# A change to a kernel

A Trainium2 kernel in Tile for eight cores. Each change is traced through the code before it is run; then its result is given, and at the end why.

## The inputs

From the reference program:

~~~python
D_MODEL = 1024
BATCH = 1
SEQ = 1024
DEPTH = 2
CTX_LEN = 256
GRID_W = 64
N_MIXERS = 2
N_ATTN_LAYERS = (DEPTH + N_MIXERS - 1) // N_MIXERS
N_CMLP_LAYERS = DEPTH // N_MIXERS
DA_HEADS = 8
DA_QK_DIM = 64
DA_V_DIM = 2 * DA_QK_DIM
Q_BLOCK = 128
ROPE_BASE = 10000.0
ROPE_AXIS_DIM = DA_QK_DIM // 2
QKV_WIDTH = 2 * DA_HEADS * DA_QK_DIM * 2 + DA_HEADS * DA_V_DIM
CHUNK = 128
CM_WIDTH = D_MODEL
CM_GROUPS = 8
CM_GROUP_DIM = CM_WIDTH // CM_GROUPS
FFN_HIDDEN = ((math.ceil(8 * D_MODEL / 3) + 255) // 256) * 256
N_MOD = 6
EPS = 1e-6
kernel_name = 'hybrid_diffattn_chunkmlp_dit'
_drawn_inputs = setup_float32
def setup_float32(seed: int = 0) -> dict:
    key = jax.random.key(0)
    ks = jax.random.split(key, 26)
    nrm = jax.random.normal
    f32 = jnp.float32
    D, NA, NB, F = D_MODEL, N_ATTN_LAYERS, N_CMLP_LAYERS, FFN_HIDDEN
    return {
        'x': nrm(ks[0], (BATCH, SEQ, D), f32),
        'c': nrm(ks[1], (BATCH, D), f32),
        'ctx': nrm(ks[2], (BATCH, CTX_LEN, D), f32),
        'c_ctx': nrm(ks[3], (D,), f32),
        'w_ada': nrm(ks[4], (DEPTH, D, N_MOD * D), f32) * (0.5 * D ** -0.5),
        'b_ada': nrm(ks[5], (DEPTH, N_MOD * D), f32) * 0.01,
        'g_mix_pre': 1.0 + 0.05 * nrm(ks[6], (DEPTH, D), f32),
        'g_mix_post': 1.0 + 0.05 * nrm(ks[7], (DEPTH, D), f32),
        'g_ffn_pre': 1.0 + 0.05 * nrm(ks[8], (DEPTH, D), f32),
        'g_ffn_post': 1.0 + 0.05 * nrm(ks[9], (DEPTH, D), f32),
        'w_qkv': nrm(ks[10], (NA, D, QKV_WIDTH), f32) * D ** -0.5,
        'w_attn_out': nrm(ks[11], (NA, DA_HEADS * DA_V_DIM, D), f32) * (DA_HEADS * DA_V_DIM) ** -0.5,
        'lam_q1': 0.1 * nrm(ks[12], (NA, DA_QK_DIM), f32),
        'lam_k1': 0.1 * nrm(ks[13], (NA, DA_QK_DIM), f32),
        'lam_q2': 0.1 * nrm(ks[14], (NA, DA_QK_DIM), f32),
        'lam_k2': 0.1 * nrm(ks[15], (NA, DA_QK_DIM), f32),
        'g_subln': 1.0 + 0.05 * nrm(ks[16], (NA, DA_V_DIM), f32),
        'w_uv': nrm(ks[17], (NB, D, 2 * CM_WIDTH), f32) * D ** -0.5,
        'b_uv': 0.02 * nrm(ks[18], (NB, 2 * CM_WIDTH), f32),
        'g_sgu': 1.0 + 0.05 * nrm(ks[19], (NB, CM_WIDTH), f32),
        'b_sgu': 0.02 * nrm(ks[20], (NB, CM_WIDTH), f32),
        'w_spatial': nrm(ks[21], (NB, CM_GROUPS, CHUNK, CHUNK), f32) * (0.5 * CHUNK ** -0.5),
        'b_spatial': 1.0 + 0.1 * nrm(ks[22], (NB, CM_GROUPS, CHUNK), f32),
        'w_cmlp_out': nrm(ks[23], (NB, CM_WIDTH, D), f32) * CM_WIDTH ** -0.5,
        'w_ffn_in': nrm(ks[24], (DEPTH, D, 2 * F), f32) * D ** -0.5,
        'w_ffn_out': nrm(ks[25], (DEPTH, F, D), f32) * F ** -0.5,
    }
def setup_float32(seed=0):
    import zlib
    import numpy as np
    out = dict(_drawn_inputs(seed))
    spreads = {}
    factors = {'g_mix_pre': 3.172,
     'g_mix_post': 2.764,
     'g_ffn_post': 2.798,
     'lam_q1': 5.112,
     'lam_q2': 64.0,
     'lam_k2': 4.638,
     'g_subln': 3.326,
     'b_uv': 8.0,
     'g_sgu': 8.0,
     'b_sgu': 46.956,
     'b_spatial': 4.602}
    for name, (base, spread) in spreads.items():
        noise = np.random.default_rng([zlib.crc32(name.encode()), seed]).standard_normal(out[name].shape)
        drawn = base * np.exp(spread * noise) if base else spread * noise
        out[name] = __import__('jax').numpy.asarray(drawn.astype(out[name].dtype))
    for name, factor in factors.items():
        out[name] = (out[name] * factor).astype(out[name].dtype)
    return out
def setup_inputs():
    return {k: jnp.asarray(v).astype(jnp.bfloat16) for k, v in setup_float32(0).items()}
~~~

## The kernel

This version passes the check below.

~~~python
import math
from contextlib import ExitStack
import ml_dtypes
import numpy as np
import concourse.bass as bass
from concourse import mybir
from concourse.replica_groups import get_cc_xor_peer_info
F32 = mybir.dt.float32
BF = mybir.dt.bfloat16
ALU = mybir.AluOpType
ACTF = mybir.ActivationFunctionType
AX = mybir.AxisListType
D = 1024
NT = 1024
NC = 256
NK = NT + NC
FH = 2816
EPS = 1e-6
GROUPS = [list(range(8))]
def input_shard_spec():
    return {}
def _rope_tables():
    inv = 10000.0 ** (-np.arange(0, 32, 2, dtype=np.float64) / 32)
    tab = np.ones((64, 2, 80))
    for half, off, n in ((0, 0, 16), (1, 16, 64)):
        ang = np.arange(n)[None, :] * inv[:, None]
        for part in (0, 1):
            r = half * 32 + part * 16
            tab[r:r + 16, 0, off:off + n] = np.cos(ang)
            tab[r:r + 16, 1, off:off + n] = np.sin(ang) * (-1 if part == 0 else 1)
    tab = np.concatenate([tab, tab], 0).astype(np.float32).reshape(128, 160)
    perm = np.zeros((128, 128), np.float32)
    for m in range(128):
        k = m + 16 if (m % 32) < 16 else m - 16
        perm[k, m] = 1.0
    return tab, perm
def kernel(tc, ins, outs):
    nc = tc.nc
    ins = {k: v[tuple(slice(None) for _ in v.shape)] for k, v in ins.items()}
    pe, act, dve, pool, sp = nc.tensor, nc.scalar, nc.vector, nc.gpsimd, nc.sync
    tab_np, perm_np = _rope_tables()
    bf = ml_dtypes.bfloat16
    tab_d = nc.inline_tensor(tab_np, name="rope_tab")
    consts_d = nc.inline_tensor(
        np.concatenate([np.eye(128, dtype=np.float32), perm_np], 1).astype(bf), name="eye_perm")
    pid = nc.sync.partition_id()
    x, ctxt = ins["x"], ins["ctx"]
    lam_init = 0.8 - 0.6 * math.exp(0.0)
    with ExitStack() as es:
        es.enter_context(tc.manual_schedule())
        cp = es.enter_context(tc.sbuf_pool(name="consts", bufs=1))
        wp = es.enter_context(tc.sbuf_pool(name="wstream", bufs=13))
        mp = es.enter_context(tc.sbuf_pool(name="main", bufs=1))
        sm = es.enter_context(tc.sbuf_pool(name="small", bufs=4))
        s1_cm = tc.sbuf_pool(name="stage1", bufs=1)
        s1 = s1_cm.__enter__()
        def chunk():
            t = wp.tile([128, 4096], BF, name="wchunk")
            return t[:]
        tab = s1.tile([128, 2, 80], F32, name="tab")
        act.dma_start(out=tab[:], in_=tab_d[:, :].rearrange("p (a b) -> p a b", b=80))
        cc = cp.tile([128, 8, 2], BF, name="cc")
        sp.dma_start(out=cc[:, :, 0], in_=ins["c"][0, :].rearrange("(p k) -> p k", k=8))
        sp.dma_start(out=cc[:, :, 1], in_=ins["c_ctx"][:].rearrange("(p k) -> p k", k=8))
        wA = chunk()[:, 0:2048].rearrange("p (k n) -> p k n", n=256)
        sp.dma_start(out=wA, in_=ins["w_ada"][0].rearrange("(p k) n -> p k n", k=8)[:, :, bass.ds(pid * 256, 256)])
        ident2 = cp.tile([128, 256], BF, name="ident2")
        sp.dma_start(out=ident2[:], in_=consts_d[:, :])
        ident = ident2[:, 0:128]
        perm = ident2[:, 128:256]
        bA = s1.tile([1, 256], BF, name="bA")
        sp.dma_start(out=bA[:], in_=ins["b_ada"][0:1, bass.ds(pid * 256, 256)])
        xt = [chunk().rearrange("p (a d) -> p a d", d=D) for _ in range(3)]
        def load_x(i):
            src = x[0, i * 128:(i + 1) * 128, :] if i < 8 else ctxt[0, (i - 8) * 128:(i - 7) * 128, :]
            return sp.dma_start(out=xt[i // 4][:, i % 4, :], in_=src)
        for i in range(4):
            load_x(i)
        wqkv = s1.tile([128, 8, 3, 128], BF, name="wqkv")
        def load_qkv(j):
            return sp.dma_start(out=wqkv[:, :, j, :], in_=ins["w_qkv"][0, :, bass.ds(pid * 128 + j * 1024, 128)].rearrange("(k p) n -> p k n", p=128))
        rows = cp.tile([64, 128], BF, name="rows")
        pool.dma_start(out=rows[0:16, :], in_=ins["g_mix_pre"].rearrange("l (k p) -> (l k) p", p=128))
        pool.dma_start(out=rows[16:32, :], in_=ins["g_ffn_pre"].rearrange("l (k p) -> (l k) p", p=128))
        pool.dma_start(out=rows[32:33, :], in_=ins["g_subln"])
        ones = cp.tile([1, 512], BF, name="ones")
        pool.memset(ones[:], 1.0)
        mhalf = cp.tile([128, 16], F32, name="mhalf")
        pool.memset(mhalf[:], -0.5)
        mone = cp.tile([128, 1], F32, name="mone")
        pool.memset(mone[:], -1.0)
        lamr = cp.tile([1, 4, 64], BF, name="lamr")
        for i, n in enumerate(("lam_q1", "lam_k1", "lam_q2", "lam_k2")):
            pool.dma_start(out=lamr[:, i, :], in_=ins[n])
        gpost = cp.tile([80, 128], BF, name="gpost")
        pool.memset(gpost[:], 0.0)
        cs_t = chunk().bitcast(F32).rearrange("p (a n) -> p a n", n=NT)
        stdc = s1.tile([128, 10, 2], BF, name="stdc")
        dve.memset(stdc[:], 0.0)
        sel = cp.tile([1, 4], BF, name="sel")
        dve.memset(sel[:], 0.0)
        dve.memset(sel[:, 0:2], 1.0)
        ones32 = cp.tile([1, 128], F32, name="ones32")
        dve.memset(ones32[:], 1.0)
        c32 = cp.tile([128, 16], F32, name="c32")
        ccf = cc[:].rearrange("p k t -> p (k t)")
        act.activation(c32[:], ccf, ACTF.Exp, scale=-1.0)
        for a in range(2):
            dve.tensor_tensor(cs_t[:, a, :].rearrange("p (i j) -> p i j", j=64),
                              tab[:, a, 0:16].unsqueeze(2).to_broadcast([128, 16, 64]),
                              tab[:, a, 16:80].unsqueeze(1).to_broadcast([128, 16, 64]), ALU.mult)
            if a == 0:
                dve.tensor_scalar(c32[:], c32[:], 1.0, None, ALU.add)
                dve.reciprocal(c32[:], c32[:])
                dve.tensor_tensor(c32[:], c32[:], ccf, ALU.mult)
                csil = cp.tile([128, 8, 4], BF, name="csil")
                c3v = c32[:].rearrange("p (k t) -> p k t", t=2)
                dve.tensor_copy(csil[:, :, 0:2], c3v)
                dve.tensor_tensor(csil[:, :, 2:4], c3v, csil[:, :, 0:2], ALU.subtract)
        cosT, sinT = cs_t[:, 0, :], cs_t[:, 1, :]
        qT = mp.tile([128, NT], BF, name="qT")
        kT = mp.tile([128, NK], BF, name="kT")
        v_sb = mp.tile([128, 10, 128], BF, name="v_sb")
        oT = mp.tile([128, 8, 128], BF, name="oT")
        oR = mp.tile([128, 8, 128], BF, name="oR")
        nlam = cp.tile([128, 1], F32, name="nlam")
        wspT = cp.tile([128, 8, 128], BF, name="wspT")
        modB = cp.tile([128, 8, 10], F32, name="modB")
        xo = mp.tile([128, D], BF, name="xo")
        wsp = cp.tile([128, 8, 128], BF, name="wsp")
        bB = cp.tile([1, 1280], BF, name="bB")
        xT = [chunk().rearrange("p (k n) -> p k n", k=8) for _ in range(3)]
        wx = s1.tile([128, 8, 3, 128], BF, name="wx")
        wc = s1.tile([128, 8, 2, 128], BF, name="wc")
        brow = s1.tile([2, 3, 128], BF, name="brow")
        ssx = s1.tile([128, 10], F32, name="ssx")
        ms = s1.tile([128, 10], F32, name="msx")
        rx = s1.tile([128, 10], F32, name="rx")
        rhl = s1.tile([128, 2, 10], BF, name="rhl")
        std2 = s1.tile([2, NK], BF, name="std2")
        cosr = s1.tile([128, NT], F32, name="cosr")
        sinr = s1.tile([128, NT], F32, name="sinr")
        rbc = s1.tile([128, NC], F32, name="rbc")
        with tc.psum_pool(name="psA", bufs=2) as pa, tc.psum_pool(name="psB", bufs=1) as pb:
            psm = pb.tile([128, 2, 4], F32, name="psmA")
            for b in range(2):
                pe.matmul(psm[:, b, :], bA[:, b * 128:(b + 1) * 128], sel[:], start=True, stop=False)
                for k in range(8):
                    pe.matmul(psm[:, b, :], wA[:, k, b * 128:(b + 1) * 128], csil[:, k, :], start=False, stop=(k == 7))
            modA = s1.tile([128, 2, 2], F32, name="modA")
            gate_inst = dve.reduce_sum(modA[:], psm[:].rearrange("p b (h t) -> p b t h", t=2), axis=AX.X)
            mcol = cp.tile([128, 16, 2], F32, name="mcol")
            mcv = mcol[:].rearrange("p (r b) t -> p r (b t)", r=8)
            with tc.collective(replica_groups=GROUPS, shared_outs=[mcol[:]], sems=1) as ccx:
                (recv,) = ccx.sems
                ccx.remote_dma_broadcast_einops(mcv, modA[:].rearrange("p b t -> p (b t)"), remote_sem=recv, repeat="R p c -> S p R c")
                ccx.wait_inc(recv, 16, acquire=[mcol[:]])
            held = [load_qkv(1), load_qkv(0)] + [load_x(i) for i in range(4, 10)] + [load_qkv(2)]
            for h_ in held[:2]:
                tc.add_manual_dep(h_.ins, gate_inst.ins.name, mybir.DependencyInfo(mybir.DependencyClass.Sync, mybir.DependencyReason.DATA), reason="broadcast first")
            sp.dma_start(out=bB[:, 0:512], in_=ins["b_ada"][0:1, bass.ds(pid * 512 + 2048, 512)])
            sp.dma_start(out=bB[:, 512:1280], in_=ins["b_ada"][1:2, bass.ds(pid * 768, 768)])
            wB = []
            for l, c0, n in ((0, pid * 512 + 2048, 512), (1, pid * 768, 512), (1, pid * 768 + 512, 256)):
                v = chunk()[:, 0:8 * n].rearrange("p (k n) -> p k n", n=n)
                sp.dma_start(out=v, in_=ins["w_ada"][l].rearrange("(p k) n -> p k n", k=8)[:, :, bass.ds(c0, n)])
                wB.append(v)
            sp.dma_start(out=xo[:], in_=x[0, bass.ds(pid * 128, 128), :])
            sp.dma_start(out=wsp[:], in_=ins["w_spatial"][0].rearrange("g p q -> p g q"))
            prow = pb.tile([128, 64], BF, name="psmA")
            pe.transpose(prow[:, 0:33], rows[0:33, :], ident[0:33, 0:33])
            gcol = cp.tile([128, 33], F32, name="gcol")
            dve.tensor_copy(gcol[:], prow[:, 0:33])
            gsub = cp.tile([128, 1], F32, name="gsub")
            dve.tensor_scalar(gsub[:], gcol[:, 32:33], 1.0 - lam_init, None, ALU.mult)
            def square(i):
                junk = s1.tile([128, D], BF, name="junk")
                act.activation(junk[:], xt[i // 4][:, i % 4, :], ACTF.Square, scale=1.0 / 32, accum_out=ssx[:, i:i + 1])
            def turn(i, eng=None):
                pt = pa.tile([128, 8, 128], BF, name="pt")
                for k in range(8):
                    pe.transpose(pt[:, k, :], xt[i // 4][:, i % 4, k * 128:(k + 1) * 128], ident)
                (act.copy if eng is act else dve.tensor_copy)(xT[i // 4][:, :, (i % 4) * 128:(i % 4) * 128 + 128], pt[:])
            def stats(c0, n):
                g = slice(c0, c0 + n)
                pool.tensor_scalar(ms[:, g], ssx[:, g], EPS, None, ALU.add)
                pool.tensor_tensor(rx[:, g], ms[:, g], mhalf[:, 0:n], ALU.pow)
            held_ps = {}
            def prep(c0, n):
                g = slice(c0, c0 + n)
                dve.tensor_tensor(stdc[:, g, c0 // 8], ms[:, g], rx[:, g], ALU.mult)
                dve.tensor_copy(rhl[:, 0, g], rx[:, g])
                dve.tensor_tensor(rhl[:, 1, g], rx[:, g], rhl[:, 0, g], ALU.subtract)
            def spread(c0, n):
                p2 = pb.tile([2, 512], F32, name="psmA")
                for i in range(n):
                    pe.matmul(p2[:, i * 128:(i + 1) * 128], stdc[:, c0 + i, :], ident, start=True, stop=True)
                pr_ = pa.tile([128, 512], F32, name="pr")
                for i in range(n):
                    for t in range(2):
                        pe.matmul(pr_[:, i * 128:(i + 1) * 128], rhl[:, t, c0 + i:c0 + i + 1].to_broadcast([128, 128]), ident, start=(t == 0), stop=(t == 1))
                act.copy(std2[:, c0 * 128:(c0 + n) * 128], p2[:, 0:n * 128])
                held_ps["r", c0] = pr_
            def tables(c0):
                pr_ = held_ps.pop(("r", c0))
                ts_ = slice(c0 * 128, (c0 + 4) * 128)
                dve.tensor_tensor(cosr[:, ts_], pr_[:], cosT[:, ts_], ALU.mult)
                dve.tensor_tensor(sinr[:, ts_], pr_[:], sinT[:, ts_], ALU.mult)
            scx = cp.tile([128, 8, 2], F32, name="scx")
            shb = cp.tile([128, 8, 2], BF, name="shb")
            def shift_rows(j0, n):
                pbr = pb.tile([2, 3, 128], F32, name="psmA")
                for k in range(8):
                    pe.matmul(pbr[:, 0:n, :], shb[:, k, :], wqkv[:, k, j0:j0 + n, :], start=(k == 0), stop=(k == 7))
                act.copy(brow[:, j0:j0 + n, :], pbr[:, 0:n, :])
            def proj(j, c, w, ks=(0, 8)):
                W_, jj = (wx, j) if c < 2 else (wc, j - 1)
                if ks[0] == 0:
                    ps = pa.tile([128, 512], F32, name="mm", bufs=3)
                    held_ps[j, c] = ps
                ps = held_ps[j, c]
                for k in range(*ks):
                    pe.matmul(ps[:, 0:w], W_[:, k, jj, :], xT[c][:, k, 0:w], start=(k == 0), stop=False)
            def shifted(j, c, w):
                ps = held_ps[j, c]
                pe.matmul(ps[:, 0:w], brow[:, j, :], std2[:, c * 512:c * 512 + w], start=False, stop=True)
                sc = 0.125 if j == 0 else 1.0
                if c < 2:
                    qs = s1.tile([128, 512], BF, name="qs", bufs=2)
                    act.activation(qs[:], ps[:], ACTF.Copy, scale=sc)
                    held_ps[j, c] = (ps, qs)
            def perm_mm(j, c):
                pr = pa.tile([128, 512], F32, name="pr")
                pe.matmul(pr[:], perm, held_ps[j, c][1][:], start=True, stop=True)
                held_ps["p", j, c] = pr
            def rope_u(j, c):
                ps, _ = held_ps.pop((j, c))
                u = s1.tile([128, 512], F32, name="u", bufs=2)
                dve.scalar_tensor_tensor(u[:], ps[:], 0.125 if j == 0 else 1.0, cosr[:, c * 512:c * 512 + 512], ALU.mult, ALU.mult)
                held_ps["u", j, c] = u
            def rope_t(j, c, dst, add_on):
                t = s1.tile([128, 512], F32, name="t", bufs=2)
                dve.tensor_tensor(t[:], held_ps.pop(("p", j, c))[:], sinr[:, c * 512:c * 512 + 512], ALU.mult)
                add_on.tensor_tensor(dst, held_ps.pop(("u", j, c))[:], t[:], ALU.add)
            def projv(pv, i0, n):
                for i in range(n):
                    W_, jj = (wx, 2) if i0 < 8 else (wc, 1)
                    o = pv[:, i * 128:(i + 1) * 128]
                    c, i_ = (i0 + i) // 4, (i0 + i) % 4
                    for k in range(8):
                        pe.matmul(o, xT[c][:, k, i_ * 128:(i_ + 1) * 128], W_[:, k, jj, :], start=(k == 0), stop=False)
                    pe.matmul(o, std2[:, (i0 + i) * 128:(i0 + i + 1) * 128], brow[:, 2, :], start=False, stop=True)
            def ev_v(pv, i0, n):
                for i in range(n):
                    act.activation(v_sb[:, i0 + i, :], pv[:, i * 128:(i + 1) * 128], ACTF.Copy, scale=rx[:, i0 + i:i0 + i + 1])
            def scale_w(eng, dst, j, t):
                for k in range(8):
                    eng(dst(k), wqkv[:, k, j, :], scx[:, k, t:t + 1])
            def dve_s(o, i, c_):
                dve.tensor_scalar(o, i, c_, None, ALU.mult)
            def act_s(o, i, c_):
                act.activation(o, i, ACTF.Copy, scale=c_)
            def pool_s(o, i, c_):
                pool.tensor_scalar(o, i, c_, None, ALU.mult)
            lp = cp.tile([1, 2, 64], F32, name="lp")
            ls = cp.tile([1, 2], F32, name="ls")
            nlam1 = cp.tile([1, 1], F32, name="nlam1")
            square(0)
            turn(0)
            square(1)
            turn(1)
            dve.tensor_tensor(lp[:, 0, :], lamr[:, 0, :], lamr[:, 1, :], ALU.mult)
            dve.tensor_tensor(lp[:, 1, :], lamr[:, 2, :], lamr[:, 3, :], ALU.mult)
            dve.reduce_sum(ls[:], lp[:], axis=AX.X)
            square(2)
            act.activation(ls[:], ls[:], ACTF.Exp)
            turn(2)
            square(3)
            dve.tensor_tensor(nlam1[:], ls[:, 1:2], ls[:, 0:1], ALU.subtract)
            dve.tensor_scalar(nlam1[:], nlam1[:], -lam_init, None, ALU.add)
            for t in range(2):
                dve.scalar_tensor_tensor(scx[:, :, t], mcol[:, 8:16, t], 1.0, gcol[:, 0:8], ALU.add, ALU.mult)
            dve.tensor_copy(shb[:], mcol[:, 0:8, :])
            turn(3)
            pl = pb.tile([128, 1], F32, name="psmA")
            pe.matmul(pl[:], ones32[:], nlam1[:], start=True, stop=True)
            scale_w(dve_s, lambda k: wx[:, k, 1, :], 1, 0)
            dve.tensor_copy(nlam[:], pl[:])
            stats(0, 4)
            scale_w(pool_s, lambda k: wc[:, k, 0, :], 1, 1)
            square(4)
            square(5)
            proj(1, 0, 512)
            prep(0, 4)
            scale_w(dve_s, lambda k: wx[:, k, 0, :], 0, 0)
            spread(0, 4)
            tables(0)
            square(6)
            turn(4)
            turn(5)
            shift_rows(0, 2)
            square(7)
            stats(4, 4)
            shifted(1, 0, 512)
            proj(0, 0, 512, (0, 4))
            square(8)
            perm_mm(1, 0)
            rope_u(1, 0)
            rope_t(1, 0, kT[:, 0:512], dve)
            proj(0, 0, 512, (4, 8))
            shifted(0, 0, 512)
            square(9)
            stats(8, 2)
            scale_w(pool_s, lambda k: wx[:, k, 2, :], 2, 0)
            prep(4, 4)
            turn(6)
            turn(7)
            prep(8, 2)
            perm_mm(0, 0)
            spread(4, 4)
            rope_u(0, 0)
            rope_t(0, 0, qT[:, 0:512], pool)
            turn(8, act)
            turn(9, act)
            tables(4)
            proj(1, 1, 512)
            spread(8, 2)
            act.copy(rbc[:], held_ps.pop(("r", 8))[:, 0:NC])
            shifted(1, 1, 512)
            proj(1, 2, 256)
            perm_mm(1, 1)
            shifted(1, 2, 256)
            rope_u(1, 1)
            rope_t(1, 1, kT[:, 512:1024], dve)
            dve.tensor_tensor(kT[:, 1024:1280], held_ps.pop((1, 2))[:, 0:256], rbc[:], ALU.mult)
            proj(0, 1, 512)
            shifted(0, 1, 512)
            shift_rows(2, 1)
            perm_mm(0, 1)
            rope_u(0, 1)
            rope_t(0, 1, qT[:, 512:1024], pool)
            scale_w(act_s, lambda k: wc[:, k, 1, :], 2, 1)
        def load_rows(w, k0, nk, n):
            v = chunk()[:, 0:nk * n].rearrange("p (k n) -> p k n", n=n)
            sp.dma_start(out=v, in_=w[k0 * 128:(k0 + nk) * 128, :].rearrange("(k p) n -> p k n", p=128))
            return v
        def load_cols(w, cols, width):
            v = chunk().rearrange("p (k n) -> p k n", n=512)
            for i, c0 in enumerate(cols):
                sp.dma_start(out=v[:, :, i * width:(i + 1) * width], in_=w[:, c0:c0 + width].rearrange("(k p) n -> p k n", p=128))
            return v
        wo = [load_rows(ins["w_attn_out"][0], 4 * i, 4, 1024) for i in range(2)]
        gsgu = cp.tile([128, D], BF, name="gsgu")
        sp.dma_start(out=gsgu[:], in_=ins["g_sgu"][0].partition_broadcast(128))
        bsgu = cp.tile([128, D], BF, name="bsgu")
        sp.dma_start(out=bsgu[:], in_=ins["b_sgu"][0].partition_broadcast(128))
        for (r0, n, l) in ((0, "g_mix_post", 0), (24, "g_ffn_post", 0), (48, "g_mix_post", 1), (72, "g_ffn_post", 1)):
            pool.dma_start(out=gpost[r0:r0 + 8, :], in_=ins[n][l].rearrange("(k p) -> k p", p=128))
        buvr = cp.tile([1, 2048], BF, name="buvr")
        pool.dma_start(out=buvr[:], in_=ins["b_uv"])
        bspr = cp.tile([1, 1024], BF, name="bspr")
        pool.dma_start(out=bspr[:], in_=ins["b_spatial"].rearrange("l g p -> l (g p)"))
        def rstd_of(ss_ap, scale):
            m = sm.tile([128, 1], F32, name="ms")
            pool.tensor_scalar(m[:], ss_ap, scale, EPS, ALU.mult, ALU.add)
            r = sm.tile([128, 1], F32, name="rstd")
            pool.tensor_tensor(r[:], m[:], mhalf[:, 0:1], ALU.pow)
            return r
        def rstd2(ss2):
            m = sm.tile([128, 1], F32, name="ms")
            dve.tensor_scalar(m[:], ss2[:, 0:1], ss2[:, 1:2], EPS, ALU.add, ALU.add)
            r = sm.tile([128, 1], F32, name="rstd")
            pool.tensor_tensor(r[:], m[:], mhalf[:, 0:1], ALU.pow)
            return r
        mB = cp.tile([128, 10], F32, name="mB")
        G = {}
        S_ = {}
        with tc.psum_pool(name="psS", bufs=2) as pss, tc.psum_pool(name="psW", bufs=2) as psw, \
                tc.sbuf_pool(name="attn", bufs=2) as ap_:
            st = [dict() for _ in range(8)]
            identL = ap_.tile([128, 128], F32, name="identL", bufs=1)
            pool.tensor_scalar(identL[:], ident, nlam[:], None, ALU.mult)
            def bank():
                return psw.tile([128, 512], F32, name="pw")
            def s_mm(q, m):
                S = pss.tile([128, 1536], F32, name="S")
                r = slice(m * 64, m * 64 + 64)
                for c0, w in ((0, 512), (512, 512), (1024, 256)):
                    pe.matmul(S[:, c0:c0 + w], qT[r, q * 128:(q + 1) * 128], kT[r, c0:c0 + w], start=True, stop=True)
                st[q]["S", m] = S
            def s_max(q, m):
                nm = sm.tile([128, 1], F32, name=f"nm{m}")
                dve.tensor_reduce(nm[:], st[q]["S", m][:, 0:NK], AX.X, ALU.max, negate=True)
                st[q]["nm", m] = nm
            def s_exp(q, m):
                pm = ap_.tile([128, NK], BF, name=f"p{m}")
                sx = sm.tile([128, 1], F32, name=f"s{m}")
                act.activation(pm[:], st[q]["S", m][:, 0:NK], ACTF.Exp, bias=st[q]["nm", m][:], accum_out=sx[:])
                st[q]["p", m], st[q]["s", m] = pm, sx
            def diag(q):
                rs = sm.tile([128, 1], F32, name="rs")
                pool.tensor_tensor(rs[:], st[q]["s", 1][:], mone[:], ALU.pow)
                dg = ap_.tile([128, 128], BF, name="dg")
                pool.tensor_scalar(dg[:], identL[:], st[q]["s", 0][:], rs[:], ALU.mult, ALU.mult)
                st[q]["dg"] = dg
            def w_mm(q, i0, n, pw):
                for i in range(n):
                    b = slice((i0 + i) * 128, (i0 + i + 1) * 128)
                    o = pw[:, i * 128:(i + 1) * 128]
                    pe.matmul(o, st[q]["p", 0][:, b], ident, start=True, stop=False)
                    pe.matmul(o, st[q]["p", 1][:, b], st[q]["dg"][:], start=False, stop=True)
                return pw
            def w_ev(q, i0, n, pw, eng):
                if "wT" not in st[q]:
                    wt_ = ap_.tile([128, 10, 128], BF, name="wT")
                    st[q]["wT"] = wt_
                eng(st[q]["wT"][:, i0:i0 + n, :].rearrange("p a b -> p (a b)"), pw[:, 0:n * 128])
            def av(q, po):
                for i in range(10):
                    pe.matmul(po[:, 0:128], st[q]["wT"][:, i, :], v_sb[:, i, :], start=(i == 0), stop=(i == 9))
            def o_copy(q, po):
                osb = ap_.tile([128, 128], F32, name="osb")
                dve.tensor_copy(osb[:], po[:, 0:128])
                st[q]["o"] = osb
            def o_sq(q):
                ss = sm.tile([128, 1], F32, name="ssa")
                junk = ap_.tile([128, 128], F32, name="junka")
                act.activation(junk[:], st[q]["o"][:], ACTF.Square, accum_out=ss[:])
                st[q]["ss"] = ss
            def o_rstd(q):
                s0 = st[q]["s", 0]
                e1 = sm.tile([128, 1], F32, name="e1")
                pool.tensor_scalar(e1[:], s0[:], s0[:], EPS, ALU.mult, ALU.mult)
                m1 = sm.tile([128, 1], F32, name="m1")
                pool.tensor_scalar(m1[:], st[q]["ss"][:], 1.0 / 128, e1[:], ALU.mult, ALU.add)
                r1 = sm.tile([128, 1], F32, name="r1")
                pool.tensor_tensor(r1[:], m1[:], mhalf[:, 0:1], ALU.pow)
                st[q]["r"] = r1
            def o_norm(q):
                on = ap_.tile([128, 128], BF, name="on")
                pool.tensor_scalar(on[:], st[q]["o"][:], st[q]["r"][:], None, ALU.mult)
                st[q]["on"] = on
            def o_turn(q, pw):
                pe.transpose(pw[:, 384:448].bitcast(BF), st[q]["on"][:], ident)
            def o_out(q, pw):
                dve.tensor_scalar(oT[:, q, :], pw[:, 384:448].bitcast(BF), gsub[:], None, ALU.mult)
            def mod_mm(n, po, off):
                o = po[:, 256 + off:260 + off]
                pe.matmul(o, bB[:, n * 128:(n + 1) * 128], sel[:], start=True, stop=False)
                for k in range(8):
                    pe.matmul(o, wB[n // 4][:, k, (n % 4) * 128:(n % 4 + 1) * 128], csil[:, k, :], start=False, stop=(k == 7))
            def mod_ev(n, po, off):
                dve.reduce_sum(mB[:, n:n + 1], po[:, 256 + off:260 + off].rearrange("p (h t) -> p t h", t=2)[:, 0:1, :], axis=AX.X)
            s_mm(0, 0)
            s_mm(0, 1)
            s_max(0, 0)
            s_max(0, 1)
            s_exp(0, 0)
            def v_part(i0, n):
                pv = bank()
                projv(pv, i0, n)
                ev_v(pv, i0, n)
            v_part(0, 4)
            s_mm(1, 0)
            s_max(1, 0)
            s_exp(0, 1)
            diag(0)
            v_part(4, 2)
            s_mm(1, 1)
            v_part(6, 2)
            v_part(8, 2)
            for q in range(1, 11):
                if q <= 8:
                    b0 = w_mm(q - 1, 0, 4, bank())
                if q < 8:
                    s_max(q, 1)
                if 0 <= q - 2 < 8:
                    po = bank()
                    av(q - 2, po)
                    o_copy(q - 2, po)
                if q < 8:
                    s_exp(q, 0)
                if q <= 8:
                    w_ev(q - 1, 0, 4, b0, act.copy)
                if q + 1 < 8:
                    s_mm(q + 1, 0)
                    s_max(q + 1, 0)
                if q <= 8:
                    b1 = w_mm(q - 1, 4, 4, bank())
                if q < 8:
                    s_exp(q, 1)
                    diag(q)
                if q <= 8:
                    w_ev(q - 1, 4, 4, b1, act.copy)
                if 0 <= q - 2 < 8:
                    o_sq(q - 2)
                bx = bank()
                if q >= 3:
                    o_turn(q - 3, bx)
                if q <= 8:
                    w_mm(q - 1, 8, 2, bx)
                    mods = {7: (6, 7), 8: (8, 9)}.get(q, (q - 1,))
                    for n in mods:
                        mod_mm(n, bx, 4 * (n % 2))
                    w_ev(q - 1, 8, 2, bx, dve.tensor_copy)
                    for n in mods:
                        mod_ev(n, bx, 4 * (n % 2))
                if q >= 3:
                    o_out(q - 3, bx)
                if 0 <= q - 2 < 8:
                    o_rstd(q - 2)
                    o_norm(q - 2)
                if q + 1 < 8:
                    s_mm(q + 1, 1)
        with tc.collective(replica_groups=GROUPS, shared_outs=[modB[:], oR[:]], sems=2) as ccx:
            recv1, recv2 = ccx.sems
            ccx.remote_dma_broadcast_einops(modB[:], mB[:], remote_sem=recv1, repeat="R p c -> S p R c")
            ccx.remote_dma_broadcast_einops(oR[:], oT[:], remote_sem=recv2, rearrange="R p S t -> S p R t")
            ccx.wait_inc(recv1, 16, acquire=[modB[:]])
            ccx.wait_inc(recv2, 16, acquire=[oR[:]])
        s1_cm.__exit__(None, None, None)
        ep = es.enter_context(tc.sbuf_pool(name="tail", bufs=1))
        py = es.enter_context(tc.psum_pool(name="psY", bufs=1))
        pm_ = es.enter_context(tc.psum_pool(name="psM", bufs=2))
        def psy_tiles():
            p0 = py.tile([128, 512], F32, name="psy0")
            p1 = py.tile([128, 512], F32, name="psy1")
            return [p0, p1]
        def keep_warm(n):
            w = pm_.tile([128, 512], F32, name="gu", bufs=4)
            for _ in range(n):
                pe.matmul(w[:], ident, kT[:, 0:512], start=True, stop=True)
        keep_warm(5)
        mvec = cp.tile([128, 80], F32, name="mvec")
        dve.tensor_copy(mvec[:, 0:32].rearrange("p (r j) -> p r j", j=4), modB[:, :, 0:4])
        dve.tensor_copy(mvec[:, 32:80].rearrange("p (r j) -> p r j", j=6), modB[:, :, 4:10])
        pgc = pm_.tile([128, 80], BF, name="ptT")
        pe.transpose(pgc[:], gpost[:], ident[0:80, 0:80])
        gg = cp.tile([128, 80], BF, name="gg")
        dve.tensor_tensor(gg[:], mvec[:], pgc[:], ALU.mult)
        for name, r0, g0 in (("f0", 16, 16), ("m1", 40, 8), ("f1", 64, 24)):
            t = cp.tile([128, 8], F32, name=f"sc{name}")
            dve.scalar_tensor_tensor(t[:], mvec[:, r0:r0 + 8], 1.0, gcol[:, g0:g0 + 8], ALU.add, ALU.mult)
            S_[name] = (t, mvec[:, r0 - 8:r0])
        def gate(name, r0):
            g = ep.tile([128, D], BF, name=f"G{name}")
            for h in range(2):
                pgb = pm_.tile([128, 4, 128], F32, name="gu", bufs=4)
                for i in range(4):
                    c_ = r0 + h * 4 + i
                    pe.matmul(pgb[:, i, :], gg[:, c_:c_ + 1].to_broadcast([128, 128]), ident, start=True, stop=True)
                (act.copy if h else dve.tensor_copy)(g[:, h * 512:(h + 1) * 512], pgb[:].rearrange("p a b -> p (a b)"))
            G[name] = g
        gate("m0", 0)
        def late_prep(l, j):
            if l == 0 and j == 3:
                gate("f0", 24)
            if l == 0 and j == 5:
                gate("m1", 48)
            if l == 0 and j == 7:
                pst = pm_.tile([128, 8, 128], BF, name="ptT")
                for g_ in range(8):
                    pe.transpose(pst[:, g_, :], wsp[:, g_, :], ident)
                dve.tensor_copy(wspT[:], pst[:])
            if l == 1 and j == 3:
                gate("f1", 72)
        def residual(psy, gname, xin, last=False):
            ss2 = sm.tile([128, 2], F32, name="ss2")
            yG = ep.tile([128, D], F32, name="yG")
            for h in range(2):
                hs = slice(h * 512, (h + 1) * 512)
                junk = ep.tile([128, 512], BF, name="junkr", bufs=2)
                act.activation(junk[:], psy[h][:], ACTF.Square, scale=1.0 / 32, accum_out=ss2[:, h:h + 1])
                if h == 1:
                    r = rstd2(ss2)
                dve.tensor_tensor(yG[:, hs], psy[h][:], G[gname][:, hs], ALU.mult)
            xn_ = ep.tile([128, D], BF if last else F32, name="xl" if last else "xres", bufs=1 if last else 2)
            for h in range(2):
                hs = slice(h * 512, (h + 1) * 512)
                dve.scalar_tensor_tensor(xn_[:, hs], yG[:, hs], r[:], xin[:, hs], ALU.mult, ALU.add)
            return xn_
        def prenorm(xr, name):
            keep_warm(19)
            ss2 = sm.tile([128, 2], F32, name="ss2")
            for h in range(2):
                hs = slice(h * 512, (h + 1) * 512)
                junk = ep.tile([128, 512], BF, name="junkr", bufs=2)
                act.activation(junk[:], xr[:, hs], ACTF.Square, scale=1.0 / 32, accum_out=ss2[:, h:h + 1])
            r = rstd2(ss2)
            xn = ep.tile([128, D], BF, name="xnb")
            hTt = ep.tile([128, 8, 128], BF, name="hTt")
            sc, sh = S_[name]
            dve.tensor_scalar(xn[:, 0:512], xr[:, 0:512], r[:], None, ALU.mult)
            act.activation(xn[:, 512:1024], xr[:, 512:1024], ACTF.Copy, scale=r[:])
            for h in range(2):
                pt = pm_.tile([128, 4, 128], BF, name="ptT", bufs=2)
                for k in range(4 * h, 4 * h + 4):
                    pe.transpose(pt[:, k % 4, :], xn[:, k * 128:(k + 1) * 128], ident)
                for k in range(4 * h, 4 * h + 4):
                    if h == 0:
                        dve.tensor_scalar(hTt[:, k, :], pt[:, k % 4, :], sc[:, k:k + 1], sh[:, k:k + 1], ALU.mult, ALU.add)
                    else:
                        act.activation(hTt[:, k, :], pt[:, k % 4, :], ACTF.Identity, scale=sc[:, k:k + 1], bias=sh[:, k:k + 1])
            return hTt
        def ffn(hTt, l):
            aT = ep.tile([128, 22, 128], BF, name="aT")
            w_in = ins["w_ffn_in"][l]
            for j in range(11):
                wc = load_cols(w_in, (j * 256, FH + j * 256), 256)
                gu = pm_.tile([128, 4, 128], F32, name="gu", bufs=4)
                for b in range(4):
                    for k in range(8):
                        pe.matmul(gu[:, b, :], wc[:, k, b * 128:(b + 1) * 128], hTt[:, k, :], start=(k == 0), stop=(k == 7))
                sg = ep.tile([128, 2, 128], F32, name="sg", bufs=2)
                act.activation(sg[:], gu[:, 0:2, :], ACTF.Silu)
                dve.tensor_tensor(aT[:, 2 * j:2 * j + 2, :], sg[:], gu[:, 2:4, :], ALU.mult)
                late_prep(l, j)
            psy = psy_tiles()
            wch = [load_rows(ins["w_ffn_out"][l], f0, min(4, 22 - f0), 1024) for f0 in range(0, 22, 4)]
            order = [(f, h) for f in range(16) for h in range(2)] + [(f, h) for h in range(2) for f in range(16, 22)]
            for f, h in order:
                pe.matmul(psy[h][:], aT[:, f, :], wch[f // 4][:, f % 4, h * 512:(h + 1) * 512], start=(f == 0), stop=(f == 21))
            return psy
        psy = psy_tiles()
        for h in range(2):
            for h8 in range(8):
                pe.matmul(psy[h][:], oR[:, h8, :], wo[h8 // 4][:, h8 % 4, h * 512:(h + 1) * 512], start=(h8 == 0), stop=(h8 == 7))
        x1 = residual(psy, "m0", xo)
        psy = ffn(prenorm(x1, "f0"), 0)
        x2 = residual(psy, "f0", x1)
        hm = prenorm(x2, "m1")
        wuv = [load_cols(ins["w_uv"][0], (c * 512,), 512) for c in (2, 3, 0, 1)]
        wcm = [load_rows(ins["w_cmlp_out"][0], 4 * i, 4, 1024) for i in range(2)]
        vg = ep.tile([128, D], F32, name="vg")
        st = sm.tile([128, 2, 6], F32, name="st")
        for c in range(2):
            cs = slice(c * 512, (c + 1) * 512)
            pv = pm_.tile([128, 512], F32, name="gu", bufs=4)
            pe.matmul(pv[:], ones[:, 0:128], buvr[:, 1024 + c * 512:1024 + (c + 1) * 512], start=True, stop=False)
            for k in range(8):
                pe.matmul(pv[:], hm[:, k, :], wuv[c][:, k, :], start=False, stop=(k == 7))
            act.activation(vg[:, cs], pv[:], ACTF.Gelu)
            dve.bn_stats(st[:, c, :], vg[:, cs])
        mv = sm.tile([128, 2], F32, name="mv")
        dve.bn_aggr(mv[:], st[:])
        rv = rstd_of(mv[:, 1:2], 1.0)
        uT = ep.tile([128, 8, 128], BF, name="uT")
        for c in range(2):
            pu = pm_.tile([128, 4, 128], F32, name="gu", bufs=4)
            for b in range(4):
                n0 = c * 512 + b * 128
                pe.matmul(pu[:, b, :], buvr[:, n0:n0 + 128], ones[:, 0:128], start=True, stop=False)
                for k in range(8):
                    pe.matmul(pu[:, b, :], wuv[2 + c][:, k, b * 128:(b + 1) * 128], hm[:, k, :], start=False, stop=(k == 7))
            act.activation(uT[:, c * 4:c * 4 + 4, :], pu[:], ACTF.Gelu)
        vn = ep.tile([128, D], BF, name="vn")
        for c in range(2):
            cs = slice(c * 512, (c + 1) * 512)
            dve.scalar_tensor_tensor(vg[:, cs], vg[:, cs], mv[:, 0:1], gsgu[:, cs], ALU.subtract, ALU.mult)
            dve.scalar_tensor_tensor(vn[:, cs], vg[:, cs], rv[:], bsgu[:, cs], ALU.mult, ALU.add)
        uS = ep.tile([128, 8, 128], BF, name="uS")
        for c in range(2):
            psv = pm_.tile([128, 4, 128], F32, name="gu", bufs=4)
            for b in range(4):
                g_ = c * 4 + b
                pe.matmul(psv[:, b, :], ones[:, 0:128], bspr[:, g_ * 128:(g_ + 1) * 128], start=True, stop=False)
                pe.matmul(psv[:, b, :], vn[:, g_ * 128:(g_ + 1) * 128], wspT[:, g_, :], start=False, stop=True)
            dve.tensor_tensor(uS[:, c * 4:c * 4 + 4, :], psv[:], uT[:, c * 4:c * 4 + 4, :], ALU.mult)
        psy = psy_tiles()
        for h in range(2):
            for k in range(8):
                pe.matmul(psy[h][:], uS[:, k, :], wcm[k // 4][:, k % 4, h * 512:(h + 1) * 512], start=(k == 0), stop=(k == 7))
        x3 = residual(psy, "m1", x2)
        psy = ffn(prenorm(x3, "f1"), 1)
        x4 = residual(psy, "f1", x3, last=True)
        fins = [chunk().rearrange("p (r n) -> p r n", n=512) for _ in range(2)]
        for f in fins:
            pool.memset(f, 0.0)
        with tc.collective(replica_groups=GROUPS, shared_outs=fins, sems=1) as ccx:
            (recv,) = ccx.sems
            for arm in tc.SwitchCoreId([mybir.EngineType.Pool]):
                rank = arm.logical % 8
                to = get_cc_xor_peer_info(arm.logical, rank, node_id_4=arm.node_id_4)
                for h in range(2):
                    ccx.remote_dma(fins[h][:, rank, :], x4[:, h * 512:(h + 1) * 512], remote_sem=recv,
                                   pid=to.peer_pid, routing_id=to.peer_routing_id, dma_engine_mask=to.peer_dma_mask)
                if rank == 0:
                    total = 2 * sum(
                        get_cc_xor_peer_info(arm.logical + r, r, node_id_4=arm.node_id_4).peer_dma_mask.bit_count()
                        for r in range(8))
                    ccx.wait_inc(recv, total, acquire=fins)
        for h in range(2):
            sp.dma_start(out=outs[0][0].rearrange("(r p) f -> p r f", p=128)[:, :, h * 512:(h + 1) * 512], in_=fins[h])
~~~

## The check

Each version is built for the chip and then run in the instruction-level simulator with its race detector on. The run must end, and the outputs must be finite and agree with the reference within bounds. A version can fail by a data race, a semaphore race, a deadlock, NaN or inf, wrong values, a read of memory that it has not written, or a refusal by the build. The simulator fills memory that was never written with NaN and refuses most reads of bytes that still belong to an earlier tile. Tile gives a tile its slot at its first write; tiles of one tag take their slots in the order in which the code first writes them, while other ready work may be reordered; a deadlock over slots is found when the kernel is built.

## Change 1, to the kernel above

~~~diff
--- before.py
+++ after.py
@@ -674,8 +674,6 @@
         psy = ffn(prenorm(x3, "f1"), 1)
         x4 = residual(psy, "f1", x3, last=True)
         fins = [chunk().rearrange("p (r n) -> p r n", n=512) for _ in range(2)]
-        for f in fins:
-            pool.memset(f, 0.0)
         with tc.collective(replica_groups=GROUPS, shared_outs=fins, sems=1) as ccx:
             (recv,) = ccx.sems
             for arm in tc.SwitchCoreId([mybir.EngineType.Pool]):
~~~

### Trace

1. There is one hunk. It removes the loop `for f in fins: pool.memset(f, 0.0)`. The loop wrote both `fins` views, each [128, 8, 512] BF over a [128, 4096] chunk of tag `wchunk` in pool `wstream` (bufs=13). No shape, semaphore, PSUM bank or index changes, and the collective and output loop stay as they are.

2. Which tiles held those slots before? Counting `chunk()` calls in order: `wA` 1, `xt` 3, `cs_t` 1, `xT` 3, `wB` 3, `wo` 2, giving 13. The first `ffn` adds 11 + 6 = 17, giving 30. `wuv` 4 and `wcm` 2 give 36. The second `ffn` adds 17, giving 53. The two `fins` tiles are therefore numbers 53 and 54 from zero, and all 13 slots have been used several times. With plain rotation they are slots 1 and 2, last held by tiles 40 and 41, which are columns j=4 and j=5 of `w_ffn_in[1]`. Whichever slots are taken, they hold earlier weights, not fresh memory.

3. Who writes `fins` now? Only `ccx.remote_dma(fins[h][:, rank, :], x4[:, h * 512:(h + 1) * 512], ...)`. In the arm for core L, `rank = arm.logical % 8` and the target is `get_cc_xor_peer_info(arm.logical, rank, ...)`.
   - Rank 0: offset 0, so core 0 writes its own `fins[h][:, 0, :]`.
   - Rank 3: 3 xor 3 = 0, so block 3 lands in core 0.
   - Rank 7: 7 xor 7 = 0, so block 7 lands in core 0.
   All eight targets are core 0. This agrees with the wait, which stands only under `if rank == 0:` and sums the masks for r in range(8), times two for h.

4. Is core 0 complete without the zeros? Blocks 0 to 7 times 512 columns cover all 4096 elements in each of the two tiles, on all 128 partitions. `ccx.wait_inc(recv, total, acquire=fins)` waits for both halves of every sender before the output DMA. The semaphore total did not count the memset, so it is unchanged. Core 0 reads only received data, and the question of its values closes there.

5. Could a peer write into core 0's slot while an older weight tile is still being read? In the old code the memset was the first write and waited for the release of the slot. Now the first access is the collective's own, through `shared_outs=fins`. `mcol`, `modB` and `oR` also enter a collective with no earlier write, but they are bufs=1 names with no predecessor, so they do not settle a reused slot. How the builder orders the ready signal against the release is not in the printed lines. This race stays only a possibility.

6. What do cores 1 to 7 read? The last loop is outside the switch and unconditional: `sp.dma_start(out=outs[0][0]..., in_=fins[h])`. On core 3, for instance, no sender targets that core and its own `remote_dma` lands in core 0. No `wait_inc` runs there either. Its [128, 8, 512] source is thus written by nobody under the name `fins`. Previously the two memsets wrote all 4096 elements per partition on every core, so the read was defined.

7. Does anything else define those bytes on core 3? `shared_outs` and `acquire` name the tiles but move no data, and `acquire` sits in the rank-0 arm. The physical bytes are the weights of step 2. A read there is of bytes that still belong to an earlier tile, which the simulator refuses. The weights are finite, so NaN is not the natural symptom. Core 3's output was zeros in the passing version, so wrong values in that core's output could not be what the check compares; the refusal of the read is what counts.

8. Neighbours of the removed instructions: the pool queue loses two writes with no explicit increment or wait attached. No circular wait appears: the chunks before `fins` have their last matmul readers in `ffn(..., 1)`, which do not depend on the collective. Space is unchanged because the tag keeps its size and 13 slots.

9. Weighing: the unwritten source on seven of eight cores is reached on every schedule, since no line writes it there. The slot-handover race on core 0 is only possible and depends on unseen ordering. The forecast is a refused read at the final output DMA on a core other than 0. The remaining doubt is whether the declaration in `shared_outs` counts as a write for the tile's ownership.

Verdict before the run: it reads memory that it has not written, or goes out of bounds (chance of passing: 10 in 100).

### Result

The version read memory that it had not written, or went out of bounds.

~~~text
concourse.bass_interp.WorkerFailure: Worker process crashed during simulation: 2 (exit code 1), 4 (exit code 1), 5 (exit code 1), 6 (exit code 1), 7 (exit code 1), 8 (exit code 1)
Worker 2 raised RuntimeError: Attempt to read data for sbuf tensor wchunk_2901 (id: 352) accessed memory that's potentially conflicting with
- wchunk_2555 (line 58, id: 325)
(The other workers' errors are in this exception's `raised`, and on stderr.)
~~~

## Trying a fix

Step 6 found this fault. Worker 2 reads `wchunk_2901`, a `fins` chunk, while its bytes belong to the earlier chunk `wchunk_2555`. Every send targets core 0, so pushing each `x4` half to all cores supplies the missing writes without the zeros.

~~~diff
--- before.py
+++ after.py
@@ -675,17 +675,10 @@
         x4 = residual(psy, "f1", x3, last=True)
         fins = [chunk().rearrange("p (r n) -> p r n", n=512) for _ in range(2)]
-        with tc.collective(replica_groups=GROUPS, shared_outs=fins, sems=1) as ccx:
-            (recv,) = ccx.sems
-            for arm in tc.SwitchCoreId([mybir.EngineType.Pool]):
-                rank = arm.logical % 8
-                to = get_cc_xor_peer_info(arm.logical, rank, node_id_4=arm.node_id_4)
-                for h in range(2):
-                    ccx.remote_dma(fins[h][:, rank, :], x4[:, h * 512:(h + 1) * 512], remote_sem=recv,
-                                   pid=to.peer_pid, routing_id=to.peer_routing_id, dma_engine_mask=to.peer_dma_mask)
-                if rank == 0:
-                    total = 2 * sum(
-                        get_cc_xor_peer_info(arm.logical + r, r, node_id_4=arm.node_id_4).peer_dma_mask.bit_count()
-                        for r in range(8))
-                    ccx.wait_inc(recv, total, acquire=fins)
+        with tc.collective(replica_groups=GROUPS, shared_outs=fins, sems=2) as ccx:
+            fsems = ccx.sems
+            for h in range(2):
+                ccx.remote_dma_broadcast_einops(fins[h], x4[:, h * 512:(h + 1) * 512], remote_sem=fsems[h], repeat="R p c -> S p R c")
+            for h in range(2):
+                ccx.wait_inc(fsems[h], 16, acquire=[fins[h]])
         for h in range(2):
             sp.dma_start(out=outs[0][0].rearrange("(r p) f -> p r f", p=128)[:, :, h * 512:(h + 1) * 512], in_=fins[h])
~~~

Each core now receives eight blocks of 512 columns in both tiles, and its output DMA waits for 16 on that half's semaphore. The form is that of the `modB` push, and no tile is added. New risks are full results instead of zeros on cores 1 to 7, and slots reused from weights whose first write is now remote, so the handover rests on the collective's ready signal. Chance of passing: 77 in 100.

The patched version passed the check.

The run confirms that with a sender for every block on every core the last read is accepted, and that the race detector accepts a remote first write to a reused slot; the patched version was not run on a chip. The patch cures the fault and keeps both memsets out. It gives up the gather to one core. The forecast lists the remote first write among "New risks": change 1 already had it on core 0.

## Why change 1 failed

The deciding rule is the check's own: most reads of bytes that still belong to an earlier tile are refused, and the output DMA's read of `fins` was. Before the change, `pool.memset(f, 0.0)` protected the read on every core, since it wrote both tiles in full. `wait_inc` cannot stand in for it: it only declares a coming count and moves no data.

On a chip (not run), cores 1 to 7 of the failing version would likely store stale bytes. Whether anything uses their outputs is not printed, so harm is unclear.

The trace in hindsight. The forecast was right, and step 6 decided it. The chunk count of step 2 recounts correctly: 13, 30, 36, 53, with tiles 53 and 54 following 40 and 41 under plain rotation. Step 4 is loose where it says that `wait_inc` waits: the call only declares the count, and it is the output DMA, as a later read of `fins`, that waits for it.

Step 7 had no support in the printed lines for "could not be what the check compares": zeros on seven cores would also suit a check that adds the cores' outputs. The runs now bear the step out. The kernel passed with zeros on cores 1 to 7, and the patched version passed with the full result there, so neither a sum nor a comparison of those cores' values fits both.

The result settles the doubt of step 9 about `shared_outs`: it did not count as a write. The handover of step 5 was put to the test by the patched version, whose first write to each reused slot is a broadcast push on every core, and the detector reported nothing. That holds for the broadcast form. The `remote_dma` form of change 1 on core 0 was not shown to pass.

To carry over. When a fill is removed before a collective, find for each core a writer of every byte that unconditional code reads afterwards. A gather that lands on one core leaves the other cores' buffers unwritten.
